# Layer with two gated FFNs, stick-breaking mixing, memory attention, final norm

A Trainium2 kernel in raw Bass, and a series of changes to it. Each change is traced through the code, then its result is given.

The kernel runs one layer over 1024 tokens of width 1024: a gated FFN, a mixing stage with stick-breaking attention and window pooling, attention to a memory, a second FFN and a final norm. SP issues DMAs, PE multiplies and transposes into the eight banks of `ps`, ACT evaluates functions and copies out the "hi" part of each value, DVE subtracts to get the "lo" part, and GPSIMD takes some subtractions and sums of squares. Most products are three matmuls over hi and lo parts. Query and key projections are spilled to DRAM through the two slots of `stage_hi` and `stage_lo` and read back per head into `q_stack`, `k_hi2` and `k_lo2`. Semaphore counts order the engines and the DMAs, including the reuse of banks and buffers.

## The inputs

The reference program's inputs, by name, type and shape:

~~~text
x: float32 [1, 1024, 1024]
mem: float32 [1, 256, 1024]
ffn1_norm: float32 [1, 1024]
ffn1_w_gate: float32 [1, 1024, 2816]
ffn1_w_up: float32 [1, 1024, 2816]
ffn1_w_down: float32 [1, 2816, 1024]
mix_norm: float32 [1, 1024]
w_in: float32 [1, 1024, 2048]
w_pool: float32 [1, 4, 128, 128]
pool_scale: float32 [1, 512]
w_out: float32 [1, 1024, 1024]
mem_q_norm: float32 [1, 1024]
mem_kv_norm: float32 [1, 1024]
mem_w_q: float32 [1, 1024, 1024]
mem_w_kv: float32 [1, 1024, 2048]
mem_w_o: float32 [1, 1024, 1024]
ffn2_norm: float32 [1, 1024]
ffn2_w_gate: float32 [1, 1024, 2816]
ffn2_w_up: float32 [1, 1024, 2816]
ffn2_w_down: float32 [1, 2816, 1024]
final_norm: float32 [1024]
~~~

## The kernel

This version passes the check below. Parts that the changes do not touch are left out, as marked.

~~~python
from contextlib import ExitStack
import concourse.bass as bass
from concourse import mybir
ALU = mybir.AluOpType
ACT = mybir.ActivationFunctionType
F32 = mybir.dt.float32
F32R = mybir.dt.float32r
AX_X = mybir.AxisListType.X
P = 128
HALF = 512
EPS = 1e-6
POOL_WINDOWS = (2, 4, 8, 16)
PAD = max(POOL_WINDOWS)
def layer_program(nc, x, mem, ffn1_norm, ffn1_w_gate, ffn1_w_up, ffn1_w_down, mix_norm, w_in, w_pool,
                  pool_scale, w_out, mem_q_norm, mem_kv_norm, mem_w_q, mem_w_kv, mem_w_o,
                  ffn2_norm, ffn2_w_gate, ffn2_w_up, ffn2_w_down, final_norm, out):
    _, SEQ, D = x.shape
    MEM = mem.shape[1]
    F = ffn1_w_gate.shape[2]
    DC = D // P
    TC = SEQ // P
    HT = HALF // P
    FC = F // P
    GROUPS = FC // 2
    MC = MEM // P
    SBW = D // 2
    HEADS = SBW // 64
    SB_SCALE = 64 ** -0.5
    MHEADS = 4
    HD = D // MHEADS // P
    MEM_SCALE = (D // MHEADS) ** -0.5
    NG = len(POOL_WINDOWS)
    PAIR_ORDER = (0, 3, 1, 2)
    AT_BLOCKS = 12
    AT_FIRST = {0: 8, 3: 0, 1: 8, 2: 0}
    assert D == 1024 and SEQ == 2 * HALF and GROUPS % 2 == 1 and MC == 2
    ctx = ExitStack()
    with ctx:
        def sb(name, shape, dt=F32, into=ctx):
            return into.enter_context(nc.sbuf_tensor(name, shape, dt))
        def sem(name):
            return ctx.enter_context(nc.semaphore(name))
# ... lines 43 to 132 left out
        q_spill_hi = nc.dram_tensor("q_spill_hi", [SBW, SEQ], F32).ap()
        q_spill_lo = nc.dram_tensor("q_spill_lo", [SBW, SEQ], F32).ap()
        k_spill_hi = nc.dram_tensor("k_spill_hi", [SBW, SEQ], F32).ap()
        k_spill_lo = nc.dram_tensor("k_spill_lo", [SBW, SEQ], F32).ap()
        ps = ctx.enter_context(nc.psum_tensor("ps", [P, 8, HALF], F32))
# ... lines 138 to 163 left out
        BANKS = 4
        LAST = 2 * DC * (GROUPS - 1)
# ... lines 166 to 184 left out
            sem("s_mem_in"), sem("s_mem_sq"), sem("s_mem_chain"), sem("s_mem_scaled"))
        s_memT_ps, s_memT_tmp, s_memT_hi, s_memT = (
            sem("s_memT_ps"), sem("s_memT_tmp"), sem("s_memT_hi"), sem("s_memT"))
        s_S, s_mx, s_nmx, s_exp, s_rinv, s_prob = (
            sem("s_S"), sem("s_mx"), sem("s_nmx"), sem("s_exp"), sem("s_rinv"), sem("s_prob"))
        s_pT_ps, s_pT_hi, s_pT = sem("s_pT_ps"), sem("s_pT_hi"), sem("s_pT")
        s_fin_in, s_yT, s_ysq, s_fvar, s_fchain, s_fstd, s_y = (
            sem("s_fin_in"), sem("s_yT"), sem("s_ysq"), sem("s_fvar"), sem("s_fchain"), sem("s_fstd"), sem("s_y"))
        s_out = [sem("s_out0"), sem("s_out1")]
        XN3_FIRST = 1
        Y_BANK = (0, 2, 0, 2, 4, 6, 0, 2)
        BC_BANK = (6, 7, 2, 3, 2, 3, 2, 6)
        X_BY_ACT, X_BANKS = (6, 7, 4, 5), (1, 3, 4, 5)
        def tok(half):
            return slice(half * HALF, (half + 1) * HALF)
        def cols(w, n):
            return w[:, n * P:(n + 1) * P].rearrange("(c p) m -> p c m", p=P)
        def wide_cols(w, n):
            rows = slice((n % 2) * D // 2, (n % 2 + 1) * D // 2)
            return w[rows, (n // 2) * 2 * P:(n // 2 + 1) * 2 * P].rearrange("(e p) m -> p e m", p=P)
        def wide(buf, slot):
            return buf[:, slot].rearrange("p c m -> p (c m)").rearrange("p (e m) -> p e m", m=2 * P)
        def plain(ap):
            return ap.bitcast(F32)
        POOL_FIRST, POOL_AMONG = 6, ((0, 0), (0, 1), (1, 2))
        wi = w_in[0]
        A_TILES = [("q", 0), ("k", 0), ("u", 0), ("q", 1), ("u", 1), ("k", 1), ("u", 2), ("q", 2), ("u", 3),
                   ("k", 2), ("v", 0), ("v", 1), ("v", 2), ("v", 3), ("q", 3), ("k", 3)]
        a_column = {"q": 0, "k": SBW, "v": 2 * SBW, "u": 3 * SBW}
        a_units, a_work, a_empty, a_done, u_done = [], [("pair", 0, 0), ("pair", 1, 2)], [], [], []
        for half in range(2):
# ... lines 216 to 241 left out
        A_PROJ = len(a_units)
# ... lines 243 to 265 left out
        def tiles(kind, lo, hi):
            return [("tile", kind, j) for j in range(lo, hi)]
        def xn_steps(q, lo, hi):
            return [("xn", q, c) for c in range(lo, hi)]
        B_STEPS = tiles("out0", 0, 1) + [("mem_rms",)] + tiles("out0", 1, 3) + [("memT",)] + tiles("out0", 3, DC)
# ... lines 271 to 288 left out
        B_TILES = [step for step in B_STEPS if step[0] == "tile"]
        b_tile = {step: n for n, step in enumerate(B_TILES)}
        ADDS = ("out0", "out1", "o0", "o1")
# ... lines 292 to 301 left out
        def pv_step(w):
            return ("PV", w // MHEADS, w % MHEADS)
# ... lines 304 to 311 left out
                if k == DC + 5:
                    steps.append(("bc", q))
                if k >= DC + 6:
                    steps.append(("xn", q, k - DC - 6))
            return steps + [("xn", q, i) for i in range(DC - 6, 5)] + [("var", q + 1), ("xn", q, 5), ("diag", q + 1),
                            ("xn", q, 6), ("xn", q, 7)]
        Y_STEPS = [(step, t) for t in range(HT) for step in ("mean", "std", "rows")]
        Y_STEPS += [("mean", HT)]
        for t in range(HT, TC):
            Y_STEPS += [("mean", t + 1)] * (t + 1 < TC) + [("std", t), ("rows", t)]
        M = HEADS * TC
        W = M // 2
        turns_before = [0]
        for m in range(M):
            i = 2 * PAIR_ORDER[m % TC // 2] + m % 2
            turns_before.append(turns_before[-1] + i // 4 + 1)
        def tile_at(m):
            return m // TC, 2 * PAIR_ORDER[m % TC // 2] + m % 2
        def pair_at(w):
            return w // (TC // 2), PAIR_ORDER[w % (TC // 2)]
# ... lines 332 to 341 left out
        def turns(m):
            i = tile_at(m)[1]
            return [(turns_before[m] + n, 4 + (turns_before[m] + n) % 3, 4 * n, min(4 * n + 4, i + 1))
                    for n in range(i // 4 + 1)]
# ... lines 346 to 348 left out
        STICK_LAG, TURN_LAG, VALUE_LAG = 1, 3, 6
        block = ctx.enter_context(nc.Block())
        @block.sync
        def _(sp):
            def x_load(t):
                sp.dma_start(x_rows[:, t, :], x[0, t * P:(t + 1) * P, :]).then_inc(s_x_in[t], 16)
            for t in range(HT):
                x_load(t)
            def ffn_loads(F_, between=None):
                def gate_up(c, first=False):
                    if not first:
                        sp.wait_ge(F_.gate_lo, c)
                    sp.dma_start(gate_raw[:], F_.gate[:, bass.ds(c * P, P)]
                                 .rearrange("(c p) m -> p c m", p=P)).then_inc(F_.gate_in, 16)
                    if not first:
                        sp.wait_ge(F_.up_lo, c)
                    sp.dma_start(up_raw[:], F_.up[:, bass.ds(c * P, P)]
                                 .rearrange("(c p) m -> p c m", p=P)).then_inc(F_.up_in, 16)
                def down(c, first=False):
                    if not first:
                        sp.wait_ge(F_.down_lo, c)
                    sp.dma_start(down_raw[:], F_.down[bass.ds(c * P, P), :]).then_inc(F_.down_in, 16)
                gate_up(0, first=True)
                if between:
                    between()
                gate_up(1)
                gate_up(2)
                down(0, first=True)
                with sp.Fori(0, FC - 3) as it:
                    gate_up(it + 3)
                    down(it + 1)
                sp.wait_ge(F_.gate_lo, FC)
                sp.dma_start(gate_raw[:].rearrange("p c m -> p (c m)"),
                             F_.down[(FC - 2) * P:(FC - 1) * P, :]).then_inc(F_.gate_in, 16)
                sp.wait_ge(F_.up_lo, FC)
                sp.dma_start(up_raw[:].rearrange("p c m -> p (c m)"),
                             F_.down[(FC - 1) * P:, :]).then_inc(F_.up_in, 16)
            ffn_loads(f1, between=lambda: [x_load(t) for t in range(HT, TC)])
            def stack_load(h):
                if h < 2:
                    sp.wait_ge(a_out, a_done[h - 2])
                else:
                    sp.wait_ge(s_z, TC * (h - 1))
                if h in (0, HEADS - 2):
                    for slot in range(2):
                        sp.wait_ge(s_spill[slot], 32 * (2 * SBW // P - (2 if h == 0 else 0)))
                rows = slice(64 * h, 64 * (h + 1))
                for to, lower, upper in ((q_stack, q_spill_hi, q_spill_lo), (k_hi2, k_spill_hi, k_spill_hi),
                                         (k_lo2, k_spill_lo, k_spill_lo)):
                    sp.dma_start(plain(to[0:64, h % 2]), lower[rows, :]).then_inc(s_stack[h % 2], 16)
                    sp.dma_start(plain(to[64:P, h % 2]), upper[rows, :]).then_inc(s_stack[h % 2], 16)
            sp.wait_ge(f1.h_lo, 2 * FC)
            for n in range(len(A_TILES) + 4):
                if n == 4:
                    sp.wait_ge(f1.out_done, 2 * DC * GROUPS)
                    sp.dma_start(wp_raw[:], w_pool[0].rearrange("g p m -> p g m")).then_inc(s_wp_in, 16)
                for k, (kind, j, half) in enumerate(a_units[:A_PROJ]):
                    if n >= 4 and n != 5 and kind in ("q", "k") and (
# ... lines 407 to 410 left out
                        sp.dma_start(to_hi[j * P:(j + 1) * P, tok(half)],
                                     plain(stage_hi[:, slot])).then_inc(s_spill[slot], 16)
                        sp.dma_start(to_lo[j * P:(j + 1) * P, tok(half)],
                                     plain(stage_lo[:, slot])).then_inc(s_spill[slot], 16)
                if n < len(A_TILES):
                    kind, j = A_TILES[n]
                    if n >= 2:
                        sp.wait_ge(a_lo, n - 1)
                    if kind == "v":
                        src, to = wide_cols(wi[:, a_column["v"]:], j), wide(wa_raw, n % 2)
                    else:
                        src, to = cols(wi, a_column[kind] // P + j), wa_raw[:, n % 2]
                    sp.dma_start(to, src).then_inc(a_in[n % 2], 16)
                if n == len(A_TILES) + 2:
                    stack_load(0)
            for h in range(1, HEADS):
                stack_load(h)
            sp.wait_ge(s_z, M)
            for n, (_, kind, j) in enumerate(B_TILES):
                if n >= 2:
                    sp.wait_ge(b_lo, n - 1)
                if kind == "mv":
                    sp.dma_start(wide(wb_raw, n % 2), wide_cols(mem_v, j)).then_inc(b_in[n % 2], 16)
# ... lines 434 to 443 left out
            sp.dma_start(gain_all[:], final_norm.rearrange("(a d) -> a d", a=1)
                         .broadcast_to([P, D])).then_inc(s_fin_in, 16)
            for t in range(TC):
                sp.wait_ge(s_y, t + 1)
                sp.dma_start(out[0, t * P:(t + 1) * P, :], y_row[:, t % 2, :]).then_inc(s_out[t % 2], 16)
            for slot in range(2):
                sp.wait_ge(s_out[slot], 16 * TC // 2)
        @block.gpsimd
        def _(pool):
# ... lines 453 to 459 left out
            for raw, hi, lo_, landed, split, done in (
                    (up_raw, up_hi, up_lo, f1.up_in, f1.up_hi, f1.up_lo),):
                pool.wait_ge(split, 1)
                pool.tensor_tensor(lo_[:], raw[:], plain(hi[:]), ALU.subtract).then_inc(done, 1)
            def sum_squares(q, c):
                nth = DC * (q - 2) + c
# ... lines 466 to 469 left out
                if c == 1:
                    if q >= 4:
                        pool.wait_ge(s_tot, q - 3)
                    pool.tensor_tensor(total, sq[:, 0], sq[:, 1], ALU.add).then_inc(s_ssq, 2)
                else:
                    pool.wait_ge(s_ssq, nth)
                    pool.tensor_tensor(total, total, sq[:, nth % 2], ALU.add).then_inc(s_ssq, 1)
            for q in range(2, 4):
                for c in range(DC):
# ... lines 479 to 523 left out
        def _(pe):
            def three(to, w_hi, w_lo, m_hi, m_lo, first, last):
                pe.matmul(to, w_lo, m_hi, start=first, stop=False)
                pe.matmul(to, w_hi, m_lo, start=False, stop=False)
# ... lines 528 to 536 left out
            def norm_bc(q):
                pe.wait_ge(s_diag, q + 1)
                pe.matmul(ps[:, BC_BANK[q], :], ones[:], diag[:], start=True, stop=True).then_inc(s_bc, 1)
# ... lines 540 to 560 left out
            def x_turn(t, c, bank, last):
                mm = pe.transpose(ps[:, bank, (t % HT) * P:(t % HT + 1) * P],
                                  x_rows[:, t, c * P:(c + 1) * P], ident[:])
                if last:
                    mm.then_inc(s_xt_ps, 1)
            for t in range(HT):
                pe.wait_ge(s_x_in[t], 16)
                for c in range(DC):
                    x_turn(t, c, c, t == HT - 1)
            pe.wait_ge(s_rows_in, 16 * 6)
            pe.wait_ge(s_xt, 1)
            rows = GP + NG
            pe.transpose(ps[:, 0, 0:rows], gain_rows[:], ident[0:rows, 0:rows]).then_inc(s_gains_ps, 1)
            pe.wait_ge(s_xt_a, X_BY_ACT.index(BC_BANK[0]) + 1)
            norm_bc(0)
            def x_turns(lo_, hi_):
                for c in range(lo_, hi_):
                    bank = X_BANKS[c % 4]
                    if c < 4:
                        pe.wait_ge(*((s_xt_a, X_BY_ACT.index(bank) + 1) if bank in X_BY_ACT else (s_xt, bank + 1)))
                    else:
                        pe.wait_ge(s_xt_a, HT + c - 3)
                    for t in range(HT, TC):
                        if c == 0:
                            pe.wait_ge(s_x_in[t], 16)
                        x_turn(t, c, bank, t == TC - 1)
            def ffn(F_, final):
                def product(c, which, half):
                    whi, wlo, ready, done, busy = (
# ... lines 590 to 619 left out
                if F_.norm == 0:
                    pe.wait_ge(s_gains, 1)
                    pe.wait_ge(s_xt, 3)
                    first(0, DC, {5: [lambda: x_turns(0, 4)]})
                    pe.wait_ge(s_xt_a, X_BY_ACT.index(BC_BANK[1]) + 1)
# ... lines 625 to 658 left out
                        elif step[0] == "tot":
                            norm_tot(step[1])
                        elif step[0] == "bc":
                            norm_bc(step[1])
            def y_turn(t):
                pe.wait_ge(f2.out_free, BANKS + LAST + DC * (t // HT + 1))
                if t in (2, 3, 6, 7):
                    pe.wait_ge(s_y, t - 1 if t < HT else t - 3)
                for c in range(DC):
                    mm = pe.transpose(ps[:, Y_BANK[t] + c // 4, (c % 4) * P:(c % 4 + 1) * P],
                                      xT[:, c, t * P:(t + 1) * P], ident[:])
                mm.then_inc(s_yT, 1)
            ffn(f1, final=False)
            def a_emptied(k):
                if a_after[k]:
                    pe.wait_ge(a_free, a_after[k])
            for step in a_work:
# ... lines 676 to 681 left out
                elif step[0] == "unit":
# ... lines 683 to 685 left out
                    for d in range(DC):
                        mm = three(ps[:, a_bank[k], :], wa_hi[:, n % 2, d, :], wa_lo[:, n % 2, d, :],
                                   act_hi[:, d, tok(half)], act_lo[:, d, tok(half)], d == 0, d == DC - 1)
                    mm.then_inc(a_out, 1)
                else:
                    _, n, k = step
                    second = A_TILES[n][1] % 2
                    pe.wait_ge(a_lo, n + 1)
                    for t in range(TC):
# ... lines 695 to 701 left out
                        if second:
                            mm.then_inc(a_out, 1)
                    if not second:
                        mm.then_inc(a_half, 1)
            pe.wait_ge(s_wp, 1)
            def pool_map(k):
                _, g, half = a_units[k]
                a_emptied(k)
                pe.wait_ge(s_pl, k - A_PROJ + 1)
                three(ps[:, a_bank[k], :], wp_hi[:, g, :], wp_lo[:, g, :],
                      pool_hi[:, half], pool_lo[:, half], True, True).then_inc(a_out, 1)
            for k in pool_first:
                pool_map(k)
            def scores(m):
                h, i = tile_at(m)
                if m % TC == 0:
                    pe.wait_ge(s_stack[h % 2], 96 * (h // 2 + 1))
                if z_free_after[m]:
                    pe.wait_ge(s_sig, 2 * z_free_after[m])
                n = (i + 1) * P
                for lo in range(0, n, HALF):
# ... lines 723 to 726 left out
                    mm = pe.matmul(z, q_stack[:, h % 2, i * P:(i + 1) * P], k_hi2[:, h % 2, keys],
                                   start=False, stop=True)
                mm.then_inc(s_z, 1)
            def turn(m):
                pe.wait_ge(s_a, m + 1)
# ... lines 732 to 754 left out
            for s in range(M + VALUE_LAG):
# ... lines 756 to 760 left out
                if s == TURN_LAG:
                    pe.wait_ge(a_free, len(a_units))
                if 0 <= s - TURN_LAG < M:
                    turn(s - TURN_LAG)
# ... lines 765 to 867 left out
        def _(act):
            def copy(to, src, scale=1.0):
                return act.activation(to, src, ACT.Copy, scale=scale)
# ... lines 871 to 875 left out
            def norm_std(q):
                act.wait_ge(s_var, q + 1)
                act.activation(std[:, q, :], var[:, q, :], ACT.Sqrt).then_inc(s_std, 1)
            def xn_hi(q, c):
                act.wait_ge(s_xn_tmp, DC * q + c + 1)
                copy(act_hi[:, c, tok(q % 2)], xn_tmp[:, c % 2]).then_inc(s_xn_hi, 1)
            def first_weights(F_):
                act.wait_ge(F_.gate_in, 16)
                copy(gate_hi[:], gate_raw[:]).then_inc(F_.gate_hi, 1)
                act.wait_ge(F_.up_in, 16)
                copy(up_hi[:], up_raw[:]).then_inc(F_.up_hi, 1)
            def ffn(F_):
                def chunk(c, parity, s, first=False, downs=True):
                    for half in range(2):
                        act.wait_ge(F_.gate_done, 2 * c + half + 1)
                        if not first:
                            act.wait_ge(F_.prod, 2 * c - 1 + half)
                        act.activation(silu[:, half], ps[:, half, :], ACT.Silu).then_inc(F_.silu, 1)
                    act.wait_ge(F_.gate_in, 16 * (c + 2))
                    copy(gate_hi[:], gate_raw[:]).then_inc(F_.gate_hi, 1)
                    for half in range(2):
                        act.wait_ge(F_.prod, 2 * c + half + 1)
                        copy(h_hi[:, 2 * parity + s, tok(half)], h_sum[:, half]).then_inc(F_.h_hi, 1)
                        if half == 0 and downs:
                            act.wait_ge(F_.down_in, 16 * (c - 1))
                            copy(down_hi[:, s], down_raw[:]).then_inc(F_.down_hi, 1)
                    act.wait_ge(F_.up_done, 2 * c + 2)
                    act.wait_ge(F_.up_in, 16 * (c + 2))
                    copy(up_hi[:], up_raw[:]).then_inc(F_.up_hi, 1)
                chunk(0, 0, 0, first=True, downs=False)
                chunk(1, 0, 1, downs=False)
                with act.Fori(0, (GROUPS - 1) // 2) as it:
                    for parity in (1, 0):
                        g = 2 * it + (1 if parity else 2)
                        act.wait_ge(F_.out_free, BANKS + 2 * DC * (g - 1))
                        chunk(2 * g, parity, 0)
                        chunk(2 * g + 1, parity, 1)
# ... lines 913 to 917 left out
            def row_square(t):
                act.wait_ge(s_x_in[t], 16)
                act.wait_ge(s_row_sq, t + 1)
                act.activation(sq[:].rearrange("p a n -> p (a n)"), x_rows[:, t, :], ACT.Square,
                               accum_out=x_sq[:, t:t + 1]).then_inc(s_row_sq, 1)
            act.wait_ge(s_const, 3)
            act.activation(x_sq[:, 0:1], ones[:, 0:1], ACT.Square).then_inc(s_row_sq, 1)
            for t in range(HT):
                row_square(t)
            norm_std(0)
            for c in X_BY_ACT:
                act.wait_ge(s_xt_ps, c + 1)
                copy(xT[:, c, tok(0)], ps[:, c, :]).then_inc(s_xt_a, 1)
            act.wait_ge(s_gains_ps, 1)
            copy(gains[:], ps[:, 0, 0:GP + NG]).then_inc(s_gains, 1)
            first_weights(f1)
            def x_copy(c):
                act.wait_ge(s_xt_ps, DC + c + 1)
                copy(xT[:, c, tok(1)], ps[:, X_BANKS[c % 4], :]).then_inc(s_xt_a, 1)
            for c in range(DC):
                xn_hi(0, c)
# ... lines 939 to 947 left out
            def a_weight(n):
                act.wait_ge(a_in[n % 2], 16 * (n // 2 + 1))
                if n >= 2:
                    if a_done[n - 2] is None:
                        act.wait_ge(a_half, A_TILES[n - 2][1] // 2 + 1)
                    else:
                        act.wait_ge(a_out, a_done[n - 2])
                copy(wa_hi[:, n % 2], wa_raw[:, n % 2]).then_inc(a_hi, 1)
            ffn(f1)
# ... lines 957 to 967 left out
            def pool_hi_part(k):
                g, half = divmod(k, 2)
                act.wait_ge(s_pooled, g + 1)
                if k >= 2:
                    act.wait_ge(a_out, A_PROJ + k - 1)
                copy(pool_hi[:, half], pooled[:, g, tok(half)]).then_inc(s_pl_hi, 1)
            spills = [0, 0]
            def empty(step):
                if step == ("split", 4):
                    act.wait_ge(s_wp_in, 16)
                    copy(wp_hi[:], wp_raw[:]).then_inc(s_wp_hi, 1)
                if step[0] == "split":
                    a_weight(step[1])
                if step[0] != "unit":
                    return
                k = step[1]
                kind, j, part = a_units[k]
                bank = ps[:, a_bank[k], :]
                if k == A_PROJ - 2:
                    pool_hi_part(0)
                    pool_hi_part(1)
                if kind != "u":
                    act.wait_ge(a_out, k + 1)
                if kind == "pool":
                    copy(act_hi[:, DC // 2 + j, tok(part)], bank,
                         scale=gains[:, GP + j:GP + j + 1]).then_inc(a_ehi, 1)
                    if k - A_PROJ + 2 < 2 * NG:
                        pool_hi_part(k - A_PROJ + 2)
                elif kind == "v":
                    copy(v_hi[:, part, (j - 1) * P:(j + 1) * P], bank[:, 0:2 * P]).then_inc(a_ehi, 1)
                elif kind in ("q", "k"):
                    slot = a_slot[k]
                    if spills[slot]:
                        act.wait_ge(s_spill[slot], 32 * spills[slot])
                    copy(stage_hi[:, slot], bank).then_inc(a_ehi, 1)
                    spills[slot] += 1
            for c in range(DC):
# ... lines 1005 to 1019 left out
            for s in range(M + VALUE_LAG):
                if s < M:
                    n = (tile_at(s)[1] + 1) * P
                    act.wait_ge(s_z, s + 1)
                    z = ps[:, slice(*z_bank[s]), :].rearrange("p b n -> p (b n)")[:, 0:n]
                    if s >= 3:
# ... lines 1026 to 1032 left out
                        act.wait_ge(s_aT_ps, turns_before[s - 3])
                    act.activation(beta[:, s % 4, 0:n], z, ACT.Sigmoid, scale=SB_SCALE).then_inc(s_sig, 1)
                if s < TURN_LAG:
                    for k in pool_among[s]:
                        empty(("unit", k))
                m = s - TURN_LAG
                if m == 0:
                    for slot in range(2):
                        act.wait_ge(s_spill[slot], 32 * (2 * SBW // P))
                if 0 <= m < M:
                    for nth, bank, first, end in turns(m):
                        act.wait_ge(s_aT_ps, nth + 1)
                        if m % 2 == 0 and first == 0 and m >= 4:
                            act.wait_ge(s_o, m // 2 - 1)
                        copy(aT_part(aT_hi, m, first, end),
                             ps[:, bank, 0:(end - first) * P].rearrange("p (j t) -> p j t", t=P)
                             ).then_inc(s_aT_hi, 1)
                if s >= VALUE_LAG and (s - VALUE_LAG) % 2 == 0:
# ... lines 1051 to 1054 left out
                    copy(act_hi[rows, h // 2, b * 2 * P:(b + 1) * 2 * P],
                         ps[rows, 7, (w % 2) * 2 * P:(w % 2 + 1) * 2 * P]).then_inc(s_o_hi, 1)
                if s == M + 2:
                    b_weight(0)
                    b_weight(1)
            for step in B_STEPS:
# ... lines 1061 to 1086 left out
                    act.wait_ge(s_mem_chain, 1)
                    act.activation(mvar[:, 2, :], mvar[:, 1, :], ACT.Sqrt).then_inc(s_mem_sq, 1)
                elif step[0] == "memT":
                    for c in range(DC):
                        act.wait_ge(s_memT_tmp, c + 1)
                        copy(memT_hi[:, c, :], mem_tmp[:, c % 2]).then_inc(s_memT_hi, 1)
                elif step[0] == "ffn":
                    first_weights(f2)
                elif step[0] == "tot":
                    norm_std(step[1])
                elif step[0] == "xn":
                    xn_hi(step[1], step[2])
                elif step[0] == "S":
                    w = step[1] * MHEADS + step[2]
# ... lines 1101 to 1112 left out
                         ps[:, 2:4, :].rearrange("p m t -> p (m t)")).then_inc(s_pT_hi, 1)
                elif step[0] == "PV":
                    _, half, h = step
                    for e in range(HD):
                        act.wait_ge(b_out, k + e + 1)
                        copy(act_hi[:, HD * h + e, tok(half)], ps[:, 4 + (k + e) % 4, :]).then_inc(b_ehi, 1)
            for c in range(DC):
                if c == 0:
                    norm_std(7)
                xn_hi(7, c)
            ffn(f2)
            def row_mean(t):
                act.wait_ge(s_yT, t + 1)
                if t:
                    act.wait_ge(s_ysq, t)
                act.activation(y_sq[:], ps[:, Y_BANK[t]:Y_BANK[t] + 2, :].rearrange("p b n -> p (b n)"),
                               ACT.Square, accum_out=fstat[:, 0, t:t + 1]).then_inc(s_ysq, 1)
            def row_std(t):
                act.wait_ge(s_fvar, t + 1)
                act.activation(fstat[:, 2, t:t + 1], fstat[:, 1, t:t + 1], ACT.Sqrt).then_inc(s_fstd, 1)
            for step, t in Y_STEPS:
                if step == "mean":
                    row_mean(t)
                elif step == "std":
                    row_std(t)
        @block.vector
        def _(dve):
            def lo(to, value, hi):
                return dve.tensor_tensor(to, value, plain(hi), ALU.subtract)
            def newton(ms, root, cols_, chain, base):
                r, t, t2, y = cols_
                dve.reciprocal(r, root).then_inc(chain, 1)
                dve.wait_ge(chain, base + 1)
                dve.tensor_tensor(t, r, r, ALU.mult).then_inc(chain, 1)
                dve.wait_ge(chain, base + 2)
                dve.tensor_tensor(t2, t, ms, ALU.mult).then_inc(chain, 1)
                dve.wait_ge(chain, base + 3)
                dve.tensor_scalar(t, t2, -0.5, 1.5, ALU.mult, ALU.add).then_inc(chain, 1)
                dve.wait_ge(chain, base + 4)
                dve.tensor_tensor(y, r, t, ALU.mult).then_inc(chain, 1)
                dve.wait_ge(chain, base + 5)
            def norm_var(q):
                if q < 2:
                    dve.wait_ge(s_row_sq, HT * (q + 1) + 1)
                    src = x_sq[:, HT * q:HT * (q + 1)]
                else:
                    dve.wait_ge(s_tot, q - 1)
                    src = ps[:, q % 2, 0:2 * HT:2]
                dve.tensor_scalar(var[:, q, :], src, 1.0 / D, EPS, ALU.mult, ALU.add).then_inc(s_var, 1)
            def norm_diag(q):
                dve.wait_ge(s_std, q + 1)
                newton(var[:, q, :], std[:, q, :], [rstd[:, q, i, :] for i in range(4)], s_chain, 5 * q)
                if q:
                    dve.wait_ge(s_bc, q)
                for j in range(HT):
                    ins = dve.tensor_scalar(diag[:, j * P:(j + 1) * P], ident[:], rstd[:, q, 3, j:j + 1], None,
                                            ALU.mult)
                ins.then_inc(s_diag, 1)
# ... lines 1171 to 1173 left out
            def xn(q, c):
                gain = {0: G1, 2: GM, 4: GQ, 6: G2}[q - q % 2]
                if c == 0:
                    dve.wait_ge(s_bc, q + 1)
                if DC * q + c >= 2:
                    dve.wait_ge(s_xn, DC * q + c - 1)
                if q < 2:
                    if q == 0 and c in X_BY_ACT:
                        dve.wait_ge(s_xt_a, X_BY_ACT.index(c) + 1)
                    elif q == 1:
                        dve.wait_ge(s_xt_a, HT + c + 1)
                    else:
                        dve.wait_ge(s_xt, c + 1)
                dve.scalar_tensor_tensor(out=xn_tmp[:, c % 2], in0=xT[:, c, tok(q % 2)],
                                         scalar=gains[:, gain + c:gain + c + 1], in1=ps[:, BC_BANK[q], :],
                                         op0=ALU.mult, op1=ALU.mult).then_inc(s_xn_tmp, 1)
                if c:
                    xn_lo(q, c - 1)
                if c == DC - 1:
                    xn_lo(q, c)
            def first_weights(F_):
                dve.wait_ge(F_.gate_hi, 1)
                lo(gate_lo[:], gate_raw[:], gate_hi[:]).then_inc(F_.gate_lo, 1)
                dve.wait_ge(F_.up_hi, 1)
                lo(up_lo[:], up_raw[:], up_hi[:]).then_inc(F_.up_lo, 1)
            def add(F_, before, k):
                half, d = divmod(k, DC)
                dve.wait_ge(F_.out_done, before + k + 1)
                dve.scalar_tensor_tensor(out=xT[:, d, tok(half)], in0=ps[:, 4 + k % 4, :], scalar=0.5,
                                         in1=xT[:, d, tok(half)], op0=ALU.mult,
                                         op1=ALU.add).then_inc(F_.out_free, 1)
            def ffn(F_):
                def chunk(c, parity, s, first=False, downs=True):
                    dve.wait_ge(F_.gate_hi, c + 2)
                    lo(gate_lo[:], gate_raw[:], gate_hi[:]).then_inc(F_.gate_lo, 1)
                    for half in range(2):
                        dve.wait_ge(F_.up_done, 2 * c + half + 1)
                        dve.wait_ge(F_.silu, 2 * c + half + 1)
                        if not first:
                            dve.wait_ge(F_.h_lo, 2 * c - 1 + half)
                        dve.tensor_tensor(h_sum[:, half], silu[:, half], ps[:, 2 + half, :],
                                          ALU.mult).then_inc(F_.prod, 1)
                        dve.wait_ge(F_.h_hi, 2 * c + half + 1)
                        lo(h_lo[:, 2 * parity + s, tok(half)], h_sum[:, half],
                           h_hi[:, 2 * parity + s, tok(half)]).then_inc(F_.h_lo, 1)
                        if half == 0 and downs:
                            dve.wait_ge(F_.down_hi, c - 1)
                            lo(down_lo[:, s], down_raw[:], down_hi[:, s]).then_inc(F_.down_lo, 1)
                    dve.wait_ge(F_.up_hi, c + 2)
                    lo(up_lo[:], up_raw[:], up_hi[:]).then_inc(F_.up_lo, 1)
                dve.sem_inc(F_.out_free, BANKS)
                chunk(0, 0, 0, first=True, downs=False)
                chunk(1, 0, 1, downs=False)
                with dve.Fori(0, (GROUPS - 1) // 2) as it:
                    for parity in (1, 0):
                        g = 2 * it + (1 if parity else 2)
                        chunk(2 * g, parity, 0)
                        chunk(2 * g + 1, parity, 1)
                        dve.wait_ge(F_.out_free, BANKS + 2 * DC * (g - 1))
                        for k in range(2 * DC):
                            add(F_, 2 * DC * (g - 1), k)
            def row_var(t):
                dve.wait_ge(s_ysq, t + 1)
                dve.tensor_scalar(fstat[:, 1, t:t + 1], fstat[:, 0, t:t + 1], 1.0 / D, EPS, ALU.mult,
                                  ALU.add).then_inc(s_fvar, 1)
            def final_rows(t):
                dve.wait_ge(s_fstd, t + 1)
                newton(fstat[:, 1, t:t + 1], fstat[:, 2, t:t + 1], [fstat[:, i, t:t + 1] for i in (3, 4, 5, 6)],
                       s_fchain, 5 * t)
                if t == 0:
                    dve.wait_ge(s_fin_in, 16)
                if t >= 2:
                    dve.wait_ge(s_out[t % 2], 16 * (t // 2))
                dve.scalar_tensor_tensor(out=y_row[:, t % 2, :],
                                         in0=ps[:, Y_BANK[t]:Y_BANK[t] + 2, :].rearrange("p b n -> p (b n)"),
                                         scalar=fstat[:, 6, t:t + 1], in1=gain_all[:], op0=ALU.mult,
                                         op1=ALU.mult).then_inc(s_y, 1)
            def x_copy(c):
                dve.wait_ge(s_xt_ps, c + 1)
                dve.tensor_copy(xT[:, c, tok(0)], ps[:, c, :]).then_inc(s_xt, 1)
            norm_var(0)
            x_copy(0)
            x_copy(1)
            norm_diag(0)
            x_copy(2)
            x_copy(3)
            dve.wait_ge(f1.gate_hi, 1)
            lo(gate_lo[:], gate_raw[:], gate_hi[:]).then_inc(f1.gate_lo, 1)
            dve.wait_ge(s_gains, 1)
            for c in range(DC):
                xn(0, c)
            norm_var(1)
# ... lines 1266 to 1284 left out
            def pool_lo_part(k):
                g, half = divmod(k, 2)
                dve.wait_ge(s_pl_hi, k + 1)
                lo(pool_lo[:, half], pooled[:, g, tok(half)], pool_hi[:, half]).then_inc(s_pl, 1)
            spills = [0, 0]
            def empty(step):
                if step == ("split", 4):
                    dve.wait_ge(s_wp_hi, 1)
                    lo(wp_lo[:], wp_raw[:], wp_hi[:]).then_inc(s_wp, 1)
                if step[0] == "split":
                    a_weight(step[1])
                elif step[0] == "unit":
                    k = step[1]
                    kind, j, part = a_units[k]
                    bank = ps[:, a_bank[k], :]
                    if k == A_PROJ - 2:
                        pool_lo_part(0)
                        pool_lo_part(1)
                    if kind == "u":
                        dve.wait_ge(a_out, k + 1)
                        if j:
                            dve.wait_ge(s_pooled, j)
                        dve.tensor_copy(u[:, PAD + part * HALF:PAD + (part + 1) * HALF], bank
                                        ).then_inc(a_free, 1)
                    else:
                        dve.wait_ge(a_ehi, a_hi_of[k] + 1)
                    if kind == "pool":
                        to = act_lo[:, DC // 2 + j, tok(part)]
                        dve.scalar_tensor_tensor(out=to, in0=bank, scalar=gains[:, GP + j:GP + j + 1],
                                                 in1=plain(act_hi[:, DC // 2 + j, tok(part)]), op0=ALU.mult,
                                                 op1=ALU.subtract).then_inc(a_free, 1)
                        if k - A_PROJ + 2 < 2 * NG:
                            pool_lo_part(k - A_PROJ + 2)
                    elif kind == "v":
                        c256 = slice((j - 1) * P, (j + 1) * P)
                        lo(v_lo[:, part, c256], bank[:, 0:2 * P], v_hi[:, part, c256]).then_inc(a_free, 1)
                    elif kind in ("q", "k"):
                        slot = a_slot[k]
                        if spills[slot]:
                            dve.wait_ge(s_spill[slot], 32 * spills[slot])
                        lo(stage_lo[:, slot], bank, stage_hi[:, slot]).then_inc(a_free, 1)
                        spills[slot] += 1
                else:
                    g = step[1]
                    w = POOL_WINDOWS[g]
                    sums = (s0, s1)[g % 2]
                    dve.wait_ge(s_wsum, g + 1)
                    dve.wait_ge(a_free, u_done[g])
                    dve.scalar_tensor_tensor(out=pooled[:, g, w:], in0=sums[:, PAD + w:], scalar=1.0 / w,
                                             in1=u[:, PAD + w:], op0=ALU.mult, op1=ALU.subtract)
                    dve.tensor_tensor(head_mean[:, 0:w], sums[:, PAD:PAD + w], recip_count[:, 0:w],
                                      ALU.mult).then_inc(s_dchain, 1)
                    dve.wait_ge(s_dchain, g + 1)
                    dve.tensor_tensor(pooled[:, g, 0:w], head_mean[:, 0:w], u[:, PAD:PAD + w],
                                      ALU.subtract).then_inc(s_pooled, 1)
# ... lines 1340 to 1361 left out
            for s in range(M + VALUE_LAG):
                if 0 <= s - STICK_LAG < M:
                    stick(s - STICK_LAG)
                if s < TURN_LAG:
                    for k in pool_among[s]:
                        empty(("unit", k))
                m = s - TURN_LAG
                if m == 0:
                    for slot in range(2):
                        dve.wait_ge(s_spill[slot], 32 * (2 * SBW // P))
                if 0 <= m < M:
                    for nth, bank, first, end in turns(m):
                        dve.wait_ge(s_aT_hi, nth + 1)
                        lo(aT_part(aT_lo, m, first, end),
                           ps[:, bank, 0:(end - first) * P].rearrange("p (j t) -> p j t", t=P),
                           aT_part(aT_hi, m, first, end)).then_inc(s_aT, 1)
# ... lines 1378 to 1387 left out
            for step in B_STEPS:
                k = b_first[step]
                if step[0] == "tile":
                    _, kind, j = step
                    if kind in ADDS:
                        half = int(kind[-1])
                        dve.wait_ge(b_out, k + 1)
                        dve.tensor_tensor(xT[:, j, tok(half)], ps[:, 4 + k % 4, :], xT[:, j, tok(half)],
                                          ALU.add).then_inc(b_free, 1)
                    elif kind == "mk":
                        dve.wait_ge(b_ehi, b_hi_of[k] + 1)
# ... lines 1399 to 1410 left out
                elif step[0] == "mem_rms":
                    dve.wait_ge(s_mem_sq, MC)
                    dve.tensor_scalar(mvar[:, 1, :], mvar[:, 0, :], 1.0 / D, EPS, ALU.mult,
                                      ALU.add).then_inc(s_mem_chain, 1)
                    dve.wait_ge(s_mem_sq, MC + 1)
                    newton(mvar[:, 1, :], mvar[:, 2, :], [mvar[:, i, :] for i in (3, 4, 5, 6)], s_mem_chain, 1)
# ... lines 1417 to 1469 left out
                xn(7, c)
            ffn(f2)
            dve.wait_ge(f2.out_free, BANKS + LAST)
            for k in range(2 * DC):
                add(f2, LAST, k)
                if k >= DC + 1 and k % 2:
                    row_var((k - DC) // 2)
                    final_rows((k - DC) // 2)
            for step, t in Y_STEPS:
                if t >= HT and step == "mean":
                    row_var(t)
                elif t >= HT and step == "rows":
                    final_rows(t)
_INS = ["x", "mem", "ffn1_norm", "ffn1_w_gate", "ffn1_w_up", "ffn1_w_down", "mix_norm", "w_in", "w_pool",
        "pool_scale", "w_out", "mem_q_norm", "mem_kv_norm", "mem_w_q", "mem_w_kv", "mem_w_o",
        "ffn2_norm", "ffn2_w_gate", "ffn2_w_up", "ffn2_w_down", "final_norm"]
def kernel(**inputs):
    import numpy as np
    from concourse import bacc
# ... lines 1489 to 1491 left out
    for name in _INS:
        a = np.ascontiguousarray(inputs[name])
        arrays[f"in_{name}"] = a
        args.append(nc.dram_tensor(f"in_{name}", a.shape, mybir.dt.from_np(a.dtype), kind="ExternalInput").ap())
    shape = arrays["in_x"].shape
    args.append(nc.dram_tensor("out_y", shape, F32, kind="ExternalOutput").ap())
# ... lines 1498 to 1501 left out
~~~

## The check

Each version is built for the chip and then run in the instruction-level simulator with its race detector on. The run must end, and the outputs must be finite and agree with the reference within bounds. A version can fail by a data race (a PSUM bank conflict among them), a semaphore race, a deadlock, NaN or inf, wrong values, a read of memory that it has not written, or a refusal by the build. The simulator fills memory that was never written with NaN and refuses most reads of bytes that still belong to an earlier tile.

## Change 1, to the kernel above

This one passes the check and is taken as given; a later change starts from it.

~~~diff
--- before.py
+++ after.py
@@ -206,7 +206,7 @@
             return buf[:, slot].rearrange("p c m -> p (c m)").rearrange("p (e m) -> p e m", m=2 * P)
         def plain(ap):
             return ap.bitcast(F32)
-        POOL_FIRST, POOL_AMONG = 6, ((0, 0), (0, 1), (1, 2))
+        POOL_FIRST, POOL_AMONG = 4, ((0, 1), (1, 2), (2, 4))
         wi = w_in[0]
         A_TILES = [("q", 0), ("k", 0), ("u", 0), ("q", 1), ("u", 1), ("k", 1), ("u", 2), ("q", 2), ("u", 3),
                    ("k", 2), ("v", 0), ("v", 1), ("v", 2), ("v", 3), ("q", 3), ("k", 3)]
@@ -384,19 +384,6 @@
                 sp.dma_start(up_raw[:].rearrange("p c m -> p (c m)"),
                              F_.down[(FC - 1) * P:, :]).then_inc(F_.up_in, 16)
             ffn_loads(f1, between=lambda: [x_load(t) for t in range(HT, TC)])
-            def stack_load(h):
-                if h < 2:
-                    sp.wait_ge(a_out, a_done[h - 2])
-                else:
-                    sp.wait_ge(s_z, TC * (h - 1))
-                if h in (0, HEADS - 2):
-                    for slot in range(2):
-                        sp.wait_ge(s_spill[slot], 32 * (2 * SBW // P - (2 if h == 0 else 0)))
-                rows = slice(64 * h, 64 * (h + 1))
-                for to, lower, upper in ((q_stack, q_spill_hi, q_spill_lo), (k_hi2, k_spill_hi, k_spill_hi),
-                                         (k_lo2, k_spill_lo, k_spill_lo)):
-                    sp.dma_start(plain(to[0:64, h % 2]), lower[rows, :]).then_inc(s_stack[h % 2], 16)
-                    sp.dma_start(plain(to[64:P, h % 2]), upper[rows, :]).then_inc(s_stack[h % 2], 16)
             sp.wait_ge(f1.h_lo, 2 * FC)
             for n in range(len(A_TILES) + 4):
                 if n == 4:
@@ -421,10 +408,18 @@
                     else:
                         src, to = cols(wi, a_column[kind] // P + j), wa_raw[:, n % 2]
                     sp.dma_start(to, src).then_inc(a_in[n % 2], 16)
-                if n == len(A_TILES) + 2:
-                    stack_load(0)
-            for h in range(1, HEADS):
-                stack_load(h)
+            sp.wait_ge(a_out, A_PROJ)
+            for h in range(HEADS):
+                if h >= 2:
+                    sp.wait_ge(s_z, TC * (h - 1))
+                if h in (0, HEADS - 2):
+                    for slot in range(2):
+                        sp.wait_ge(s_spill[slot], 32 * (2 * SBW // P - (2 if h == 0 else 0)))
+                rows = slice(64 * h, 64 * (h + 1))
+                for to, lower, upper in ((q_stack, q_spill_hi, q_spill_lo), (k_hi2, k_spill_hi, k_spill_hi),
+                                         (k_lo2, k_spill_lo, k_spill_lo)):
+                    sp.dma_start(plain(to[0:64, h % 2]), lower[rows, :]).then_inc(s_stack[h % 2], 16)
+                    sp.dma_start(plain(to[64:P, h % 2]), upper[rows, :]).then_inc(s_stack[h % 2], 16)
             sp.wait_ge(s_z, M)
             for n, (_, kind, j) in enumerate(B_TILES):
                 if n >= 2:
~~~

## Change 2, to the kernel above

~~~diff
--- before.py
+++ after.py
@@ -206,7 +206,7 @@
             return buf[:, slot].rearrange("p c m -> p (c m)").rearrange("p (e m) -> p e m", m=2 * P)
         def plain(ap):
             return ap.bitcast(F32)
-        POOL_FIRST, POOL_AMONG = 6, ((0, 0), (0, 1), (1, 2))
+        POOL_FIRST, POOL_AMONG = 4, ((0, 1), (1, 2), (2, 4))
         wi = w_in[0]
         A_TILES = [("q", 0), ("k", 0), ("u", 0), ("q", 1), ("u", 1), ("k", 1), ("u", 2), ("q", 2), ("u", 3),
                    ("k", 2), ("v", 0), ("v", 1), ("v", 2), ("v", 3), ("q", 3), ("k", 3)]
@@ -662,10 +662,10 @@
                             norm_bc(step[1])
             def y_turn(t):
                 pe.wait_ge(f2.out_free, BANKS + LAST + DC * (t // HT + 1))
-                if t in (2, 3, 6, 7):
-                    pe.wait_ge(s_y, t - 1 if t < HT else t - 3)
+                if t >= 2:
+                    pe.wait_ge(s_y, t - 1)
                 for c in range(DC):
-                    mm = pe.transpose(ps[:, Y_BANK[t] + c // 4, (c % 4) * P:(c % 4 + 1) * P],
+                    mm = pe.transpose(ps[:, 2 * (t % 2) + c // 4, (c % 4) * P:(c % 4 + 1) * P],
                                       xT[:, c, t * P:(t + 1) * P], ident[:])
                 mm.then_inc(s_yT, 1)
             ffn(f1, final=False)
@@ -983,7 +983,7 @@
                 k = step[1]
                 kind, j, part = a_units[k]
                 bank = ps[:, a_bank[k], :]
-                if k == A_PROJ - 2:
+                if k == A_PROJ:
                     pool_hi_part(0)
                     pool_hi_part(1)
                 if kind != "u":
~~~

The change re-divides the pool units, has `y_turn` write banks `2 * (t % 2)` with a `s_y` wait for every `t >= 2`, and moves ACT's first `pool_hi_part` calls to `k == A_PROJ`. Two things are to be checked: whether `row_mean` and `final_rows` read the banks `y_turn` fills for every `t`, and whether DVE's `pool_lo_part` calls can always obtain `s_pl_hi` without blocking ACT.

`y_turn` now transposes row tile `t` into bank `2 * (t % 2) + c // 4`, so tiles 0 to 7 fill the bank pairs that start at 0, 2, 0, 2, 0, 2, 0, 2. `row_mean` and `final_rows` still index `Y_BANK = (0, 2, 0, 2, 4, 6, 0, 2)`. The lists differ at `t` = 4 and `t` = 5.

For `t` = 4 both readers take banks 4 and 5, which `y_turn(4)` did not write. They hold FFN products, which `add` read as `ps[:, 4 + k % 4, :]`. `y_turn(4)` waits for `out_free` at `BANKS + LAST + 16`, so these reads follow all sixteen adds: they are ordered and find written data. Output rows 512 to 767 are therefore built from old products instead of `xT`.

DVE keeps `pool_lo_part(0)` at `A_PROJ - 2`, so it stands at `s_pl_hi` until ACT reaches unit `A_PROJ`. There ACT makes both calls before its own `act.wait_ge(a_out, k + 1)`, and they need only `s_pooled` at 1. The damage is in the final rows, as wrong values.

Verdict: it gives wrong values.

Result: the version gave wrong values.

~~~text
output 0 (1, 1024, 1024): relative error 7.078e-01 (under 2e-2 is asked for); farthest at (0, 514, 688): -43.60675048828125 for 18.59601402282715
~~~

## Change 3, to the kernel above

~~~diff
--- before.py
+++ after.py
@@ -206,7 +206,7 @@
             return buf[:, slot].rearrange("p c m -> p (c m)").rearrange("p (e m) -> p e m", m=2 * P)
         def plain(ap):
             return ap.bitcast(F32)
-        POOL_FIRST, POOL_AMONG = 6, ((0, 0), (0, 1), (1, 2))
+        POOL_FIRST, POOL_AMONG = 4, ((0, 1), (1, 2), (2, 4))
         wi = w_in[0]
         A_TILES = [("q", 0), ("k", 0), ("u", 0), ("q", 1), ("u", 1), ("k", 1), ("u", 2), ("q", 2), ("u", 3),
                    ("k", 2), ("v", 0), ("v", 1), ("v", 2), ("v", 3), ("q", 3), ("k", 3)]
@@ -1245,7 +1245,7 @@
                 if t >= 2:
                     dve.wait_ge(s_out[t % 2], 16 * (t // 2))
                 dve.scalar_tensor_tensor(out=y_row[:, t % 2, :],
-                                         in0=ps[:, Y_BANK[t]:Y_BANK[t] + 2, :].rearrange("p b n -> p (b n)"),
+                                         in0=ps[:, 2 * (t % 2):2 * (t % 2) + 2, :].rearrange("p b n -> p (b n)"),
                                          scalar=fstat[:, 6, t:t + 1], in1=gain_all[:], op0=ALU.mult,
                                          op1=ALU.mult).then_inc(s_y, 1)
             def x_copy(c):
@@ -1297,7 +1297,7 @@
                     k = step[1]
                     kind, j, part = a_units[k]
                     bank = ps[:, a_bank[k], :]
-                    if k == A_PROJ - 2:
+                    if k == A_PROJ:
                         pool_lo_part(0)
                         pool_lo_part(1)
                     if kind == "u":
~~~

The change re-divides the pool units, makes `final_rows` read banks `2 * (t % 2)`, and moves DVE's first two `pool_lo_part` calls to `k == A_PROJ`. Two things are to be checked: whether `pool_lo_part` still supplies `s_pl` before `pool_map` needs it without a cyclic wait, and whether `final_rows` reads, for every `t`, the banks into which `y_turn` put that row tile.

ACT still runs `pool_hi_part(0)` and `pool_hi_part(1)` at unit `A_PROJ - 2`, which raises `s_pl_hi` to 2. DVE calls `pool_lo_part(0)` and `pool_lo_part(1)` at the head of unit `A_PROJ`, before its wait on `a_ehi`. PE's `pool_map(A_PROJ)` waits for `s_pl` at 1 and only then raises `a_out`. DVE needs nothing from that matmul to raise `s_pl`, so no circle forms.

`y_turn(4)` fills `Y_BANK[4]`, banks 4 and 5, but `final_rows(4)` now reads banks 0 and 1. Those belong to `y_turn(6)`, whose waits are `out_free` and `s_y` at 6 - 3 = 3, met once `final_rows(2)` is done. `final_rows(4)` waits for `s_fstd` at 5. ACT raises that after `row_mean(5)`, so it follows `y_turn(5)` and no later transpose.

PE's write of banks 0 and 1 for tile 6 and DVE's read for tile 4 are thus unordered. The Trainium skill's page "PSUM — Partial Sum Buffer" calls such a pair in one bank and quadrant a collision. The read would also take another tile's row, but the conflict arises before any output is compared.

Verdict: it fails with a data race.

Result: the version failed with a data race.

~~~text
PsumBankConflict: PSUM bank conflict (core 0): DVE READ(ps) and the earlier PE WRITE(ps) both use PSUM bank 0, partitions 0-31, and nothing orders them: the earlier instruction is PE instruction #10333 and engine DVE is only synchronized with PE instructions through #10329. Two engines may not access one 2048-byte PSUM bank within the same 32-partition quadrant at the same time, reads included and whether or not their bytes overlap (here partitions 0-127 on PE and 0-127 on DVE): the bank is one single-ported RAM per partition and the hardware does not arbitrate. On trn2 the NEFF runs to completion and NRT reports TRAINIUM_NC_ERROR_TYPE_PSUM_COLLISION (NRT_EXEC_COMPLETED_WITH_ERR, code 1004), a colliding read can return corrupted data and a colliding Activation or DVE write is mostly dropped; measured for every pairing of a PE write, an Activation read or write and a DVE read or write in one block, clean across quadrants and across banks. Order the two with a semaphore wait, or put them on different banks. (neuron-cc's scheduler fences such pairs, in a pass concourse does not run; Tile serializes the accesses to each PSUM bank.)
[cut]
~~~

## Change 4, on top of change 1

~~~diff
--- before.py
+++ after.py
@@ -188,11 +188,10 @@
         s_S, s_mx, s_nmx, s_exp, s_rinv, s_prob = (
             sem("s_S"), sem("s_mx"), sem("s_nmx"), sem("s_exp"), sem("s_rinv"), sem("s_prob"))
         s_pT_ps, s_pT_hi, s_pT = sem("s_pT_ps"), sem("s_pT_hi"), sem("s_pT")
-        s_fin_in, s_yT, s_ysq, s_fvar, s_fchain, s_fstd, s_y = (
-            sem("s_fin_in"), sem("s_yT"), sem("s_ysq"), sem("s_fvar"), sem("s_fchain"), sem("s_fstd"), sem("s_y"))
+        s_fin_in, s_yT, s_ysq, s_fchain, s_fstd, s_y = (
+            sem("s_fin_in"), sem("s_yT"), sem("s_ysq"), sem("s_fchain"), sem("s_fstd"), sem("s_y"))
         s_out = [sem("s_out0"), sem("s_out1")]
         XN3_FIRST = 1
-        Y_BANK = (0, 2, 0, 2, 4, 6, 0, 2)
         BC_BANK = (6, 7, 2, 3, 2, 3, 2, 6)
         X_BY_ACT, X_BANKS = (6, 7, 4, 5), (1, 3, 4, 5)
         def tok(half):
@@ -315,10 +314,6 @@
                     steps.append(("xn", q, k - DC - 6))
             return steps + [("xn", q, i) for i in range(DC - 6, 5)] + [("var", q + 1), ("xn", q, 5), ("diag", q + 1),
                             ("xn", q, 6), ("xn", q, 7)]
-        Y_STEPS = [(step, t) for t in range(HT) for step in ("mean", "std", "rows")]
-        Y_STEPS += [("mean", HT)]
-        for t in range(HT, TC):
-            Y_STEPS += [("mean", t + 1)] * (t + 1 < TC) + [("std", t), ("rows", t)]
         M = HEADS * TC
         W = M // 2
         turns_before = [0]
@@ -657,10 +652,10 @@
                             norm_bc(step[1])
             def y_turn(t):
                 pe.wait_ge(f2.out_free, BANKS + LAST + DC * (t // HT + 1))
-                if t in (2, 3, 6, 7):
-                    pe.wait_ge(s_y, t - 1 if t < HT else t - 3)
+                if t >= 2:
+                    pe.wait_ge(s_y, t - 1)
                 for c in range(DC):
-                    mm = pe.transpose(ps[:, Y_BANK[t] + c // 4, (c % 4) * P:(c % 4 + 1) * P],
+                    mm = pe.transpose(ps[:, 2 * (t % 2) + c // 4, (c % 4) * P:(c % 4 + 1) * P],
                                       xT[:, c, t * P:(t + 1) * P], ident[:])
                 mm.then_inc(s_yT, 1)
             ffn(f1, final=False)
@@ -978,7 +973,7 @@
                 k = step[1]
                 kind, j, part = a_units[k]
                 bank = ps[:, a_bank[k], :]
-                if k == A_PROJ - 2:
+                if k == A_PROJ:
                     pool_hi_part(0)
                     pool_hi_part(1)
                 if kind != "u":
@@ -1116,20 +1111,14 @@
                     norm_std(7)
                 xn_hi(7, c)
             ffn(f2)
-            def row_mean(t):
+            for t in range(TC):
                 act.wait_ge(s_yT, t + 1)
                 if t:
                     act.wait_ge(s_ysq, t)
-                act.activation(y_sq[:], ps[:, Y_BANK[t]:Y_BANK[t] + 2, :].rearrange("p b n -> p (b n)"),
+                act.activation(y_sq[:], ps[:, 2 * (t % 2):2 * (t % 2) + 2, :].rearrange("p b n -> p (b n)"),
                                ACT.Square, accum_out=fstat[:, 0, t:t + 1]).then_inc(s_ysq, 1)
-            def row_std(t):
-                act.wait_ge(s_fvar, t + 1)
+                act.wait_ge(s_fchain, 6 * t + 1)
                 act.activation(fstat[:, 2, t:t + 1], fstat[:, 1, t:t + 1], ACT.Sqrt).then_inc(s_fstd, 1)
-            for step, t in Y_STEPS:
-                if step == "mean":
-                    row_mean(t)
-                elif step == "std":
-                    row_std(t)
         @block.vector
         def _(dve):
             def lo(to, value, hi):
@@ -1227,20 +1216,19 @@
                         dve.wait_ge(F_.out_free, BANKS + 2 * DC * (g - 1))
                         for k in range(2 * DC):
                             add(F_, 2 * DC * (g - 1), k)
-            def row_var(t):
+            def final_rows(t):
                 dve.wait_ge(s_ysq, t + 1)
                 dve.tensor_scalar(fstat[:, 1, t:t + 1], fstat[:, 0, t:t + 1], 1.0 / D, EPS, ALU.mult,
-                                  ALU.add).then_inc(s_fvar, 1)
-            def final_rows(t):
+                                  ALU.add).then_inc(s_fchain, 1)
                 dve.wait_ge(s_fstd, t + 1)
                 newton(fstat[:, 1, t:t + 1], fstat[:, 2, t:t + 1], [fstat[:, i, t:t + 1] for i in (3, 4, 5, 6)],
-                       s_fchain, 5 * t)
+                       s_fchain, 6 * t + 1)
                 if t == 0:
                     dve.wait_ge(s_fin_in, 16)
                 if t >= 2:
                     dve.wait_ge(s_out[t % 2], 16 * (t // 2))
                 dve.scalar_tensor_tensor(out=y_row[:, t % 2, :],
-                                         in0=ps[:, Y_BANK[t]:Y_BANK[t] + 2, :].rearrange("p b n -> p (b n)"),
+                                         in0=ps[:, 2 * (t % 2):2 * (t % 2) + 2, :].rearrange("p b n -> p (b n)"),
                                          scalar=fstat[:, 6, t:t + 1], in1=gain_all[:], op0=ALU.mult,
                                          op1=ALU.mult).then_inc(s_y, 1)
             def x_copy(c):
@@ -1292,7 +1280,7 @@
                     k = step[1]
                     kind, j, part = a_units[k]
                     bank = ps[:, a_bank[k], :]
-                    if k == A_PROJ - 2:
+                    if k == A_PROJ:
                         pool_lo_part(0)
                         pool_lo_part(1)
                     if kind == "u":
@@ -1361,9 +1349,6 @@
                     for k in pool_among[s]:
                         empty(("unit", k))
                 m = s - TURN_LAG
-                if m == 0:
-                    for slot in range(2):
-                        dve.wait_ge(s_spill[slot], 32 * (2 * SBW // P))
                 if 0 <= m < M:
                     for nth, bank, first, end in turns(m):
                         dve.wait_ge(s_aT_hi, nth + 1)
@@ -1468,13 +1453,9 @@
             for k in range(2 * DC):
                 add(f2, LAST, k)
                 if k >= DC + 1 and k % 2:
-                    row_var((k - DC) // 2)
                     final_rows((k - DC) // 2)
-            for step, t in Y_STEPS:
-                if t >= HT and step == "mean":
-                    row_var(t)
-                elif t >= HT and step == "rows":
-                    final_rows(t)
+            for t in range(HT, TC):
+                final_rows(t)
 _INS = ["x", "mem", "ffn1_norm", "ffn1_w_gate", "ffn1_w_up", "ffn1_w_down", "mix_norm", "w_in", "w_pool",
         "pool_scale", "w_out", "mem_q_norm", "mem_kv_norm", "mem_w_q", "mem_w_kv", "mem_w_o",
         "ffn2_norm", "ffn2_w_gate", "ffn2_w_up", "ffn2_w_down", "final_norm"]
~~~

The change uses banks `2 * (t % 2)` for the final rows, folds `s_fvar` into `s_fchain`, drops `Y_STEPS`, moves the first pool parts to `k == A_PROJ`, and removes DVE's `s_spill` wait. Two things are to be checked: whether the `s_fchain` thresholds in `newton` and on ACT match six increments per row tile, and whether `aT_lo` is written only after the spills have read the staging buffers.

Each `final_rows(t)` raises `s_fchain` six times: once by `tensor_scalar`, five times in `newton`. Tile `t` thus begins at 6t, and the variance brings 6t + 1, the count ACT awaits before `Sqrt`. `newton` gets base 6t + 1 and waits for 6t + 2 to 6t + 6, each raised by the operation just before.

The rows use banks `2 * (t % 2)` in `y_turn`, in ACT's square and in `final_rows` alike. For `t >= 2` PE waits for `s_y` at t - 1, which `final_rows(t - 2)`, last reader of that bank pair, raises.

Sixteen query and key units send two DMAs of 16 each, so `s_spill` ends at 256 per slot. ACT keeps `act.wait_ge(s_spill[slot], 32 * (2 * SBW // P))`, which is 256, before its first copy into `aT_hi`. DVE's first `aT_lo` write waits for `s_aT_hi` at 1, raised by that copy, so it follows every spill.

At unit `A_PROJ` ACT makes both hi parts before waiting for `a_out`; DVE then supplies `s_pl` to `pool_map`. No wait closes a circle.

Verdict: it passes the check.

Result: the version passed the check.

## Change 5, to the kernel above

~~~diff
--- before.py
+++ after.py
@@ -206,7 +206,7 @@
             return buf[:, slot].rearrange("p c m -> p (c m)").rearrange("p (e m) -> p e m", m=2 * P)
         def plain(ap):
             return ap.bitcast(F32)
-        POOL_FIRST, POOL_AMONG = 6, ((0, 0), (0, 1), (1, 2))
+        POOL_FIRST, POOL_AMONG = 4, ((0, 1), (1, 2), (2, 4))
         wi = w_in[0]
         A_TILES = [("q", 0), ("k", 0), ("u", 0), ("q", 1), ("u", 1), ("k", 1), ("u", 2), ("q", 2), ("u", 3),
                    ("k", 2), ("v", 0), ("v", 1), ("v", 2), ("v", 3), ("q", 3), ("k", 3)]
@@ -1036,9 +1036,6 @@
                     for k in pool_among[s]:
                         empty(("unit", k))
                 m = s - TURN_LAG
-                if m == 0:
-                    for slot in range(2):
-                        act.wait_ge(s_spill[slot], 32 * (2 * SBW // P))
                 if 0 <= m < M:
                     for nth, bank, first, end in turns(m):
                         act.wait_ge(s_aT_ps, nth + 1)
@@ -1366,9 +1363,6 @@
                     for k in pool_among[s]:
                         empty(("unit", k))
                 m = s - TURN_LAG
-                if m == 0:
-                    for slot in range(2):
-                        dve.wait_ge(s_spill[slot], 32 * (2 * SBW // P))
                 if 0 <= m < M:
                     for nth, bank, first, end in turns(m):
                         dve.wait_ge(s_aT_hi, nth + 1)
~~~

The change re-divides the pool units between `POOL_FIRST` and `POOL_AMONG` and removes the `s_spill` waits at `m == 0` on ACT and DVE. Two things are to be checked: whether all spill DMAs have read `stage_hi` and `stage_lo` before `aT_lo` can overwrite their bytes, and whether PE, ACT and DVE process the pool units in an order whose waits can all be met.

`2 * SBW // P` is 8: each slot serves eight query or key units, with two DMAs of 16 per unit, so `s_spill[0]` ends at 256. In `empty`, ACT and DVE wait for at most 32 * 7 = 224, before the eighth use. SP's `stack_load(0)` asks for 192; 256 is asked only at `h` = 6, after `s_z` reaches 40.

Queue order does not fill the gap. By the Trainium skill's page "DMA: Bandwidth & Descriptors", a completed descriptor shows that earlier ones of its queue and engine have finished reading. `stack_load(0)` is issued in pass `n` = 18, and pass `n` = 19, open only to the spill branch, follows it. `s_stack[0]` at 96 in `scores(0)` says nothing about that pass, and `s_stack[1]` is first awaited at `m` = 8. At `s` = 3 DVE needs only `s_aT_hi` at 1 and writes `aT_lo` while the last spill of slot 0 can still be reading `stage_lo`.

The pool units close: a unit's `pool_hi_part` call asks for `a_out` at k + 1, which that unit has already awaited, and `pool_map` needs an `s_pl` supplied at least two units earlier.

Verdict: it fails with a data race.

Result: the version failed with a data race.

~~~text
RaceCondition: Single-core race (core 0)
WRITE(aT_lo) without proper synchronization with prior op READ(stage_lo) that updates s_spill0 to 256, but this WRITE only waited on s_spill0 >= 224. The prior op is SDMA packets on HWDGE queue of SP (qSPDynamicHW) engines 0,1,2,3,4,5,6,7,8,9,10,11,12,13,14,15 (#126 on engine 0).
Prior Instruction I-188 :  SP DMACopy out=[dt.float32@k_spill_lo_set+393216:[[1024, 128], [1, 512]]] in=[dt.float32@stage_lo_set:[[1024, 128], [1, 512]]] queue=qSPDynamicHW mode=Copy oob_is_err=True cce_op=AluOpType.bypass single_packet=False ant_dge_precooked=True  update:S[s_spill0]+=16
[cut]
~~~

## Change 6, on top of change 4

~~~diff
--- before.py
+++ after.py
@@ -1026,9 +1026,6 @@
                     for k in pool_among[s]:
                         empty(("unit", k))
                 m = s - TURN_LAG
-                if m == 0:
-                    for slot in range(2):
-                        act.wait_ge(s_spill[slot], 32 * (2 * SBW // P))
                 if 0 <= m < M:
                     for nth, bank, first, end in turns(m):
                         act.wait_ge(s_aT_ps, nth + 1)
~~~

The change removes ACT's `s_spill` waits at `m == 0`, before its first copy into `aT_hi`. Two things are to be checked: whether the remaining waits order every spill DMA's read of `stage_hi` and `stage_lo` before ACT's first copy into `aT_hi`, and whether DVE's writes to `aT_lo`, which wait on `s_aT_hi`, are ordered after those reads too.

In the version it starts from, SP leaves the loop over `n`, which issues every spill, before its loop over `h` issues the first stack load. For `h` = 0 it asks for `s_spill` at only 192 of 256 per slot, so this wait does not cover every pair. The six stack DMAs then enter the same SP queue. A spill spans 128 partitions and a stack DMA 64 rows; 16 divides both, so each runs on all 16 engines. The Trainium skill's page "DMA: Bandwidth & Descriptors" states that when a later descriptor of one queue and engine completes, an earlier one has finished reading.

PE's `scores(0)` waits for `s_stack[0]` at 96, which is six times 16, so all six are complete and every spill has read its staging bytes. PE raises `s_z` after that, and ACT has awaited `s_z` since `s` = 0, while its first copy into `aT_hi` comes at `s` = 3.

DVE's first write to `aT_lo` waits for `s_aT_hi` at 1. ACT raises this count with that copy, so the `aT_lo` writes follow the same spill reads.

Verdict: it passes the check.

Result: the version passed the check.

## Change 7, on top of change 4

~~~diff
--- before.py
+++ after.py
@@ -1026,9 +1026,6 @@
                     for k in pool_among[s]:
                         empty(("unit", k))
                 m = s - TURN_LAG
-                if m == 0:
-                    for slot in range(2):
-                        act.wait_ge(s_spill[slot], 32 * (2 * SBW // P))
                 if 0 <= m < M:
                     for nth, bank, first, end in turns(m):
                         act.wait_ge(s_aT_ps, nth + 1)
@@ -1080,8 +1077,6 @@
                     for c in range(DC):
                         act.wait_ge(s_memT_tmp, c + 1)
                         copy(memT_hi[:, c, :], mem_tmp[:, c % 2]).then_inc(s_memT_hi, 1)
-                elif step[0] == "ffn":
-                    first_weights(f2)
                 elif step[0] == "tot":
                     norm_std(step[1])
                 elif step[0] == "xn":
@@ -1106,6 +1101,7 @@
                     for e in range(HD):
                         act.wait_ge(b_out, k + e + 1)
                         copy(act_hi[:, HD * h + e, tok(half)], ps[:, 4 + (k + e) % 4, :]).then_inc(b_ehi, 1)
+            first_weights(f2)
             for c in range(DC):
                 if c == 0:
                     norm_std(7)
@@ -1137,7 +1133,7 @@
                 dve.wait_ge(chain, base + 5)
             def norm_var(q):
                 if q < 2:
-                    dve.wait_ge(s_row_sq, HT * (q + 1) + 1)
+                    dve.wait_ge(s_row_sq, HT * (q + 1))
                     src = x_sq[:, HT * q:HT * (q + 1)]
                 else:
                     dve.wait_ge(s_tot, q - 1)
@@ -1164,7 +1160,7 @@
                 if q < 2:
                     if q == 0 and c in X_BY_ACT:
                         dve.wait_ge(s_xt_a, X_BY_ACT.index(c) + 1)
-                    elif q == 1:
+                    elif q == 1 and c < HT:
                         dve.wait_ge(s_xt_a, HT + c + 1)
                     else:
                         dve.wait_ge(s_xt, c + 1)
@@ -1231,15 +1227,16 @@
                                          in0=ps[:, 2 * (t % 2):2 * (t % 2) + 2, :].rearrange("p b n -> p (b n)"),
                                          scalar=fstat[:, 6, t:t + 1], in1=gain_all[:], op0=ALU.mult,
                                          op1=ALU.mult).then_inc(s_y, 1)
-            def x_copy(c):
-                dve.wait_ge(s_xt_ps, c + 1)
-                dve.tensor_copy(xT[:, c, tok(0)], ps[:, c, :]).then_inc(s_xt, 1)
+            def x_copy(half, c):
+                dve.wait_ge(s_xt_ps, DC * half + c + 1)
+                dve.tensor_copy(xT[:, c, tok(half)],
+                                ps[:, X_BANKS[c % 4] if half else c, :]).then_inc(s_xt, 1)
             norm_var(0)
-            x_copy(0)
-            x_copy(1)
+            x_copy(0, 0)
+            x_copy(0, 1)
             norm_diag(0)
-            x_copy(2)
-            x_copy(3)
+            x_copy(0, 2)
+            x_copy(0, 3)
             dve.wait_ge(f1.gate_hi, 1)
             lo(gate_lo[:], gate_raw[:], gate_hi[:]).then_inc(f1.gate_lo, 1)
             dve.wait_ge(s_gains, 1)
~~~

The change removes ACT's `s_spill` waits, moves its `first_weights(f2)` after `B_STEPS`, lowers the `s_row_sq` threshold in `norm_var`, gives DVE's `x_copy` a `half` argument, and makes `xn(1, c)` wait on `s_xt` from `c` equal to `HT`. Two things are to be checked: whether `s_row_sq` at the new threshold covers every `x_sq` column read, and whether `s_xt` reaches each count `xn` awaits.

`s_row_sq` is first raised by ACT's activation on `ones[:, 0:1]`, which writes only `x_sq[:, 0:1]`. Each `row_square(t)` then adds 1 and writes column `t` through `accum_out`. A count of 4 therefore stands for that first activation and for tiles 0, 1 and 2.

`norm_var(0)` now waits for `HT * (q + 1)` = 4 and reads `x_sq[:, HT * q:HT * (q + 1)]`, columns 0 to 3. `row_square(3)` itself waits for `s_row_sq` at t + 1 = 4, so the same count that releases DVE only lets ACT begin column 3. Nothing orders ACT's write of column 3 before DVE's read, and the read meets memory that was never written. `norm_var(1)` has the same shortage, with column 7 at count 8.

The second place holds another fault. The four calls rewritten for the new signature, `x_copy(0, 0)` to `x_copy(0, 3)`, raise `s_xt` to 4, while `xn(1, 4)` now waits for 5. `norm_var(0)` stands ahead of all `x_copy` and `xn` calls on DVE, so the read of `x_sq` is met first.

Verdict: it reads memory that it has not written, or goes out of bounds.

Result: the version read memory that it had not written, or went out of bounds.

~~~text
RuntimeError: Attempt to read data for sbuf tensor x_sq (id: 19) accessed memory that's partially uninitialized
~~~
